# A change to a kernel

A Trainium2 kernel in raw Bass. Each change is traced through the code before it is run; then its result is given, and at the end why.

## The inputs

From the reference program:

~~~python
D_MODEL = 1024
BATCH = 1
SEQ = 512
DEPTH = 2
N_MIXERS = 2
N_ATTN_LAYERS = (DEPTH + 1) // 2
N_RWKV_LAYERS = DEPTH // 2
HEAD_DIM = 64
N_HEADS = D_MODEL // HEAD_DIM
N_META = 16
BLOCK = 128
D_FF = ((-(-8 * D_MODEL // 3)) + 255) // 256 * 256
DECAY_LORA = max(32, int(round(1.8 * D_MODEL ** 0.5 / 32)) * 32)
AAA_LORA = max(32, int(round(1.8 * D_MODEL ** 0.5 / 32)) * 32)
MV_LORA = max(32, int(round(1.3 * D_MODEL ** 0.5 / 32)) * 32)
GATE_LORA = max(32, int(round(0.6 * D_MODEL ** 0.8 / 32)) * 32)
RMS_EPS = 1e-6
GN_EPS = 64e-5
L2_EPS = 1e-12
kernel_name = 'hybrid_stickbreak_rwkv7_block'
_drawn_inputs = setup_inputs
def setup_inputs(seed: int = 0) -> dict:
    key = jax.random.key(seed)
    ks = jax.random.split(key, 32)
    D, H, N, F = D_MODEL, N_HEADS, HEAD_DIM, D_FF
    NA, NR = N_ATTN_LAYERS, N_RWKV_LAYERS
    def nrm(k, shape, scale):
        return jax.random.normal(k, shape, jnp.float32) * scale
    return {
        'x': nrm(ks[0], (BATCH, SEQ, D), 1.0),
        'meta_tokens': nrm(ks[1], (N_META, D), 1.0),
        'attn_norm': 1.0 + nrm(ks[2], (NA, D), 0.05),
        'w_qkv': nrm(ks[3], (NA, D, 3 * D), D ** -0.5),
        'w_o_attn': nrm(ks[4], (NA, D, D), D ** -0.5),
        'rwkv_norm': 1.0 + nrm(ks[5], (NR, D), 0.05),
        'rwkv_mu': jax.random.uniform(ks[6], (NR, 6, D), jnp.float32),
        'w_rkv': nrm(ks[7], (NR, 3, D, D), D ** -0.5),
        'w_o_rwkv': nrm(ks[8], (NR, D, D), D ** -0.5),
        'w0': jax.random.uniform(ks[9], (NR, D), jnp.float32, minval=-6.5, maxval=-1.5),
        'w1': nrm(ks[10], (NR, D, DECAY_LORA), D ** -0.5),
        'w2': nrm(ks[11], (NR, DECAY_LORA, D), DECAY_LORA ** -0.5),
        'a0': nrm(ks[12], (NR, D), 0.1),
        'a1': nrm(ks[13], (NR, D, AAA_LORA), D ** -0.5),
        'a2': nrm(ks[14], (NR, AAA_LORA, D), AAA_LORA ** -0.5),
        'v0': 1.0 + nrm(ks[15], (NR, D), 0.1),
        'v1': nrm(ks[16], (NR, D, MV_LORA), D ** -0.5),
        'v2': nrm(ks[17], (NR, MV_LORA, D), MV_LORA ** -0.5),
        'g1': nrm(ks[18], (NR, D, GATE_LORA), D ** -0.5),
        'g2': nrm(ks[19], (NR, GATE_LORA, D), GATE_LORA ** -0.5),
        'k_k': 0.85 + nrm(ks[20], (NR, D), 0.05),
        'k_a': 1.0 + nrm(ks[21], (NR, D), 0.05),
        'r_k': nrm(ks[22], (NR, H, N), 0.1),
        'ln_x_w': 1.0 + nrm(ks[23], (NR, D), 0.05),
        'ln_x_b': nrm(ks[24], (NR, D), 0.01),
        'ffn_norm': 1.0 + nrm(ks[25], (DEPTH, D), 0.05),
        'w_ffn_in': nrm(ks[26], (DEPTH, D, 2 * F), D ** -0.5),
        'w_ffn_out': nrm(ks[27], (DEPTH, F, D), F ** -0.5),
        'final_norm': 1.0 + nrm(ks[28], (D,), 0.05),
    }
def setup_inputs(seed=0):
    import zlib
    import numpy as np
    out = dict(_drawn_inputs(seed))
    spreads = {}
    factors = {'w1': 2.951,
     'w2': 2.902,
     'a0': 3.776,
     'v0': 72.452,
     'k_k': 2.712,
     'ln_x_w': 2.853,
     'ln_x_b': 8.0,
     'v1': 2.739,
     'v2': 2.753}
    for name, (base, spread) in spreads.items():
        noise = np.random.default_rng([zlib.crc32(name.encode()), seed]).standard_normal(out[name].shape)
        drawn = base * np.exp(spread * noise) if base else spread * noise
        out[name] = jnp.asarray(drawn.astype(out[name].dtype))
    for name, factor in factors.items():
        out[name] = (out[name] * factor).astype(out[name].dtype)
    return out
~~~

## The kernel

This version passes the check below. Parts that the changes do not touch are left out, as marked.

~~~python
import math
import concourse.bass as bass
from concourse import mybir
from concourse.alu_op_type import AluOpType as ALU
from contextlib import ExitStack
F32 = mybir.dt.float32
F32R = mybir.dt.float32r
BF16 = mybir.dt.bfloat16
ACT = mybir.ActivationFunctionType
ds = bass.ds
P = 128
D = 1024
T = 528
# ... lines 14 to 26 left out
C = 64
CHUNKS = -(-T // C)
TP = CHUNKS * C
# ... lines 30 to 98 left out
def split_lo(k, j, kt):
    k.nc.vector.tensor_tensor(k.w_lo[j][:, 0:kt, :], k.raw[j][:, 0:kt, :],
                              k.w_hi[j][:, 0:kt, :].bitcast(F32), ALU.subtract).then_inc(k.lo_ready[j].h, 1)
# ... lines 102 to 135 left out
class Attention:
# ... lines 137 to 288 left out
    def vector(self, dve):
# ... lines 290 to 294 left out
        def low(m):
            dve.wait_ge(self.xh_r.h, m + 1)
            nc.vector.scalar_tensor_tensor(k.x_lo[:, m, :], k.res[:, m, :], gain(m), k.x_hi[:, m, :].bitcast(F32), ALU.mult,
                                           ALU.subtract).then_inc(self.xl_r.h, 1)
# ... lines 299 to 327 left out
        def rest_low(p, hp):
            n = 4 * p + 2 * hp + 1
            dve.wait_ge(self.rhi_r.h, n + 1)
            nc.vector.tensor_tensor(self.part(b.rest_lo[hp], 1), self.part(b.rest[hp], 1),
                                    self.part(b.rest_hi[hp], 1).bitcast(F32), ALU.subtract).then_inc(self.rlo_far.h, 1)
# ... lines 333 to 342 left out
        def sums_low(p, hp):
            dve.wait_ge(self.shi_r.h, 2 * p + hp + 1)
            nc.vector.tensor_tensor(b.sum_lo[hp][:], b.rest[hp][:, 512:SCORES], b.sum_hi[hp][:].bitcast(F32),
                                    ALU.subtract).then_inc(self.slo_r.h, 1)
# ... lines 347 to 367 left out
        for p in range(PAIRS):
# ... lines 369 to 400 left out
            nc.vector.tensor_tensor(b.o_lo[:, p, 0:META], k.psg[:, 1, 0:META], b.o_hi[:, p, 0:META].bitcast(F32), ALU.subtract)
            nc.vector.tensor_tensor(b.o_lo[:, p, META:T], k.psg[:, 0, :], b.o_hi[:, p, META:T].bitcast(F32),
                                    ALU.subtract).then_inc(self.olo_r.h, 1)
            if not last:
                evict(3 * p + 4, 1)
    def gpsimd(self, pool):
# ... lines 407 to 439 left out
        for p in range(PAIRS):
            for hp in range(2):
                n = 4 * p + 2 * hp
                pool.wait_ge(self.rhi_r.h, n + 1)
                nc.gpsimd.tensor_tensor(self.part(b.rest_lo[hp], 0), self.part(b.rest[hp], 0),
                                        self.part(b.rest_hi[hp], 0).bitcast(F32), ALU.subtract).then_inc(self.rlo_near.h, 1)
# ... lines 446 to 457 left out
    def tensor(self, pe, out):
# ... lines 459 to 470 left out
        def products(i, t, c):
            j, out = i % 2, self.banks(i)[c]
            hi, lo = k.x_hi[:, t, c * HALF:c * HALF + HALF], k.x_lo[:, t, c * HALF:c * HALF + HALF]
            for n, (w, x) in enumerate(((k.w_hi[j], hi), (k.w_hi[j], lo), (k.w_lo[j], hi))):
                done = mm(out, w[:, t, :], x, start=t == 0 and n == 0, stop=t == KT - 1 and n == 2)
            if t == KT - 1:
                done.then_inc(self.half_d.h if c == 0 else k.unit_done[j].h, 1)
        def half(i, c, tiles=range(KT)):
# ... lines 479 to 483 left out
            for t in tiles:
                products(i, t, c)
# ... lines 486 to 563 left out
        for t in range(KT + lag):
            if t + ROWS_AHEAD < KT:
                turn(t + ROWS_AHEAD)
            if t < KT:
                pe.wait_ge(self.xl_r.h, t + 1)
                products(0, t, 0)
                products(0, t, 1)
# ... lines 571 to 573 left out
            if t >= lag:
                products(1, t - lag, 0)
                products(1, t - lag, 1)
# ... lines 577 to 659 left out
    s.one, s.five, s.six, s.two = Reused(att.turn_d, 8), Reused(att.z_d, 16), Reused(att.later_d, 16), Reused(att.half_d, 24)
# ... lines 661 to 675 left out
    before = ((FIRST_PAIRS + 1) // 2, FIRST_PAIRS // 2)[pair_set(q)]
# ... lines 677 to 679 left out
    def at(name, shape, offset, dt=F32):
# ... lines 681 to 717 left out
class Mlp:
# ... lines 719 to 763 left out
    def third_low(self, dve):
        k, u = self.k, self.u0 + 2
        dve.wait_ge(k.hi_ready[0].h, u // 2 + 1)
        k.nc.vector.tensor_tensor(self.b.third_lo[:], k.raw[0][:, 0:KT, :], self.b.third_hi[:].bitcast(F32), ALU.subtract)\
# ... lines 768 to 1032 left out
    def low_raw(self, dve, q):
        p = self.b.sets[pair_set(q)]
        self.wait_of(dve, self.s.high_a, q)
        self.k.nc.vector.tensor_tensor(p.lo[:], self.raw(q)[:, 0:3].rearrange("p a t c -> p (a t) c"), p.hi[:].bitcast(F32),
                                       ALU.subtract).then_inc(self.s.low_a.h, 1)
    def low_sums(self, dve, q, which):
# ... lines 1039 to 1041 left out
        self.k.nc.vector.tensor_tensor(p.s_lo[:, part], p.s[:, part], p.s_hi[:, part].bitcast(F32), ALU.subtract)\
# ... lines 1043 to 1049 left out
        same = raw[:, 3:4].to_broadcast([P, 2, KQ, P])
# ... lines 1051 to 1083 left out
    def middle_low(self, dve, c):
        dve.wait_ge(self.mh_r.h, c + 1)
        self.k.nc.vector.tensor_tensor(self.b.mid_lo[:, c % FHALF, self.t0:T], self.b.up[c % 2][:, self.t0:T],
                                       self.b.mid_hi[:, c % FHALF, self.t0:T].bitcast(F32), ALU.subtract).then_inc(self.ml_r.h, 1)
    def input_sum(self, dve, i):
# ... lines 1089 to 1093 left out
        if i in (1, 2):
            dve.wait_ge(s.t.h, s.t.at(4 * self.n + i))
            out, a, x = ((b.ts[:, 1], b.ts[:, 0], b.xq[:, 3]), (b.ts[:, 3], b.ts[:, 1], b.xq[:, 2]))[i - 1]
            self.k.nc.vector.scalar_tensor_tensor(out, a, -1.0, x, ALU.mult, ALU.subtract).then_inc(s.t.h, 1)
        else:
            out, a, x = (b.ts[:, 0], b.xq[:, 0], b.xq[:, 1]) if i == 0 else (b.ts[:, 2], b.xq[:, 3], b.xq[:, 1])
            self.k.nc.vector.tensor_tensor(out, a, x, ALU.subtract).then_inc(s.t.h, 1)
    def low_input(self, dve, i):
# ... lines 1102 to 1104 left out
        self.k.nc.vector.tensor_tensor(q[1], q[2], q[0].bitcast(F32), ALU.subtract).then_inc(s.bl.h, 1)
# ... lines 1106 to 1110 left out
    def vector(self, dve, b):
# ... lines 1112 to 1129 left out
        def low(m):
            dve.wait_ge(self.xh_r.h, m + 1)
            nc.vector.scalar_tensor_tensor(b.x_lo[:, m, self.t0:T], k.res[:, m, self.t0:T], self.gain(m),
                                           b.x_hi[:, m, self.t0:T].bitcast(F32), ALU.mult,
                                           ALU.subtract).then_inc(self.xl_r.h, 1)
# ... lines 1135 to 1485 left out
    def tensor(self, pe, b):
# ... lines 1487 to 1492 left out
        def products(i, rows, x_hi, x_lo, count):
            for c in range(len(self.spans)):
                for t in rows:
                    done = self.part(pe, i, t, x_hi, x_lo, count, c)
            return done
        self.first.finish(pe, self)
        for m in range(3, KT):
            u = begin(m)
            products(m, range(KT), b.o_hi, b.o_lo, KT).then_inc(k.unit_done[u % 2].h, 1)
# ... lines 1502 to 1506 left out
        for i in range(KT, KT + 2 * PLAIN):
# ... lines 1508 to 1519 left out
            else:
                products(i, range(KT), b.x_hi, b.x_lo, KT).then_inc(k.unit_done[u % 2].h, 1)
# ... lines 1522 to 1566 left out
        k, (at, size) = self.k, self.spans[c]
# ... lines 1568 to 1671 left out
        self.nc, self.at, self.end = nc, at, end
# ... lines 1673 to 1676 left out
        at = -(-self.at // 32) * 32
        assert at + size <= self.end, name
        self.at = at + size
# ... lines 1680 to 1687 left out
class Front:
# ... lines 1689 to 1725 left out
    def small_lo(self, dve, n):
        r, width = self.r, self.widths[n]
        dve.wait_ge(self.small_r.h, 2 * n + 1)
        self.k.nc.vector.tensor_tensor(by_width(r.small_lo[n][:], width), repeated(r.small_raw[n], width),
                                       by_width(r.small_hi[n][:].bitcast(F32), width), ALU.subtract).then_inc(self.small_r.h, 1)
# ... lines 1731 to 1781 left out
    def low_half(self, dve, m, c):
        hi, lo = self.dest(m)
        dve.wait_ge(self.hi_r.h, KT * c + m + 1)
        self.k.nc.vector.tensor_tensor(lo[:, self.cols(c)], self.r.tmp[m][:, self.cols(c)], hi[:, self.cols(c)].bitcast(F32),
                                       ALU.subtract).then_inc((self.odd_r if m % 2 else self.even_r).h, 1)
# ... lines 1787 to 1797 left out
    def weights_lo(self, dve, i):
        k, j = self.k, (self.u0 + i) % 2
        if i == V2:
            dve.wait_ge(k.hi_ready[j].h, (self.u0 + i) // 2 + 1)
            k.nc.vector.tensor_tensor(k.w_hi[j][C:P, 0:KT, :], k.raw[j][C:P, 0:KT, :],
                                      k.w_hi[j][C:P, 0:KT, :].bitcast(F32), ALU.subtract).then_inc(k.lo_ready[j].h, 1)
            return
        if i in self.narrow:
            width = self.narrow[i]
            dve.wait_ge(k.hi_ready[j].h, (self.u0 + i) // 2 + 1)
            k.nc.vector.tensor_tensor(by_width(k.w_lo[j][:, 0:KT, :], width), repeated(k.raw[j][:, 0:KT, :], width),
                                      by_width(k.w_hi[j][:, 0:KT, :].bitcast(F32), width), ALU.subtract)\
# ... lines 1810 to 1831 left out
    def low(self, eng, n):
        hi, lo = self.dest(n)
        eng.wait_ge(self.hi_r.h, KT + n + 1)
        eng.tensor_tensor(lo, self.r.tmp[n % AHEAD][:], hi.bitcast(F32), ALU.subtract)\
# ... lines 1836 to 2027 left out
    def vector(self, dve):
# ... lines 2029 to 2036 left out
        def v_evict(m):
            first, out = r.kk_in[:, m, PAD:TP], r.vv[:, m, PAD:TP]
            self.wait_freed(dve, V_UNITS[m] if m else V2)
            nc.vector.tensor_tensor(first, first, out, ALU.subtract).then_inc(self.v_step.h, 1)
# ... lines 2041 to 2045 left out
        def hidden_low(index, rank, ps, done):
            dve.wait_ge(self.hid_h.h, index + 1)
            for at in range(rank, P, 2 * rank):
                part = r.hid_s[at:at + rank, :].rearrange("p (a b) -> p a b", a=2)
                last = nc.vector.tensor_tensor(part, ps[at:at + rank], part.bitcast(F32), ALU.subtract)
# ... lines 2051 to 2059 left out
        def square_low(m):
            q = m % 2
            dve.wait_ge(self.sq_r.h, m + 1)
            nc.vector.tensor_tensor(r.sq_lo[q][:], r.sq[q][:], r.sq_hi[q][:].bitcast(F32), ALU.subtract)\
# ... lines 2064 to 2113 left out
        nc.vector.tensor_tensor(r.hid_s[C:P, :], r.hid[C:P, :], r.hid_s[C:P, :].bitcast(F32), ALU.subtract)\
# ... lines 2115 to 2164 left out
        nc.vector.tensor_tensor(r.n_split[low, :], r.n16[low, :], r.n_split[low, :].bitcast(F32),
                                ALU.subtract).then_inc(self.norm_r.h, 1)
# ... lines 2167 to 2170 left out
        nc.vector.tensor_tensor(r.ghid_lo, r.ghid[:, 0, :], r.ghid_hi[:, 0, :].bitcast(F32), ALU.subtract)
        for at in (G_REST, 3 * G_REST):
            part = slice(at, at + G_REST)
            nc.vector.tensor_tensor(r.ghid_hi[part, 1, :], r.ghid[part, 1, :], r.ghid_hi[part, 1, :].bitcast(F32), ALU.subtract)
# ... lines 2175 to 2196 left out
        at = VECTORS.index(('mu', 0))
# ... lines 2198 to 2425 left out
def chunk_stage(k, r, g2, wo):
    nc = k.nc
    with ExitStack() as tmp:
# ... lines 2429 to 2487 left out
        def steps(eng, step):
            for c in range(CHUNKS):
                step(c, c + 1, c % 2, c + 1 < CHUNKS)
        res_in, g_in, g_split, gate_d, gate_r = (
# ... lines 2492 to 2499 left out
        def sync(sp):
# ... lines 2501 to 2536 left out
            sp.dma_start(r.g_raw[:, 0, :, :], g2.src(0, 0)).then_inc(g_in.h, 16)
            for at in range(0, P, G_REST):
                sp.dma_start(r.g_raw[at:at + G_REST, 1, :, :], g2.src(0, 1)).then_inc(g_in.h, 16)
            keep_low(2)
            sp.wait_ge(inv_in.h, 64)
            for n in range(CHUNKS):
                if 1 < n < CHUNKS - 1:
# ... lines 2544 to 2549 left out
            sp.wait_ge(quad.h, 2 * CHUNKS)
# ... lines 2551 to 2555 left out
        def scalar(act):
# ... lines 2557 to 2576 left out
            def end_decay(n, p):
                nc.scalar.activation(w_end[p][:], r.gs[:, :, ds(n * C + C - 1, 1)], ACT.Exp,
                                     scale=DECAY).then_inc(wend_r.h, 1)
            def gate_out(c):
                act.wait_ge(gate_d.h, c + 1)
                nc.scalar.activation(chunk(r.gs, c), gate_ps.rearrange("p (m c) -> p m c", c=C), ACT.Copy)\
                    .then_inc(gate_r.h, 1)
            def av_out(n, p):
                act.wait_ge(av_d.h, n + 1)
                nc.scalar.activation(av[p][:], a_ps, ACT.Copy).then_inc(av_r.h, 1)
            def step(c, n, q, prep):
                p = 1 - q
                if c + 3 < CHUNKS and c:
                    lower(c + 3)
                if prep:
                    keys_turned(n, p)
                if 0 < c < CHUNKS - 4:
                    decays(c + 4)
                if c + 4 == CHUNKS:
                    act.wait_ge(scaled_p.h, CHUNKS)
                    nc.scalar.activation(bk[(CHUNKS - 1) % 3][:, :, 0, :], chunk(r.kk_in, CHUNKS - 1), ACT.Copy).then_inc(bk_r.h, 1)
                if prep:
                    values_turned(n, p)
                if not prep:
                    act.wait_ge(dx_d.h, level_count(c, 1))
                    unit_hi(k, act, u0, KT)
                act.wait_ge(u_d.h, c + 1)
                nc.scalar.activation(uv[q][C:P, :, :], u_ps[C:P].rearrange("p b (m c) -> p (b m) c", c=C),
                                     ACT.Copy).then_inc(u_r.h, 1)
                if prep:
                    if c > 0:
                        act.wait_ge(state_r.h, c)
                    end_decay(n, p)
                if not prep:
                    unit_hi(k, act, u0 + 1, KT)
                if c:
                    act.wait_ge(y_d.h, c)
                    nc.scalar.activation(chunk(r.xn, c), wy_ps, ACT.Copy).then_inc(y_r.h, 1)
                if c == 0:
                    lower(3)
                    decays(4)
                if prep:
                    act.wait_ge(t_d.h, level_count(n, 1))
                    nc.scalar.activation(quarter[:], t_ps, ACT.Copy).then_inc(quarter_r.h, 1)
                if prep:
                    gate_out(c)
                    av_out(n, p)
            decays(1)
            lower(0)
            keys_turned(0, 0)
            values_turned(0, 0)
            decays(2)
            lower(1)
            lower(2)
            decays(3)
            end_decay(0, 0)
            act.wait_ge(g_in.h, (1 + P // G_REST) * 16)
            nc.scalar.activation(r.g_hi[:], r.g_raw[:], ACT.Copy).then_inc(g_split.h, 1)
            av_out(0, 0)
            steps(act, step)
        def gpsimd(pool):
            def products(n):
                pool.wait_ge(exps.h, n + 1)
                if n >= 3:
                    pool.wait_ge(quad.h, 2 * (n - 2))
                nc.gpsimd.tensor_tensor(bk[n % 3][:, :, 1, :], chunk(r.aa, n), ch.w_inv[:], ALU.mult)
                nc.gpsimd.tensor_tensor(chunk(r.kk_in, n), chunk(r.kk_in, n), ch.w_inv[:], ALU.mult).then_inc(scaled_p.h, 1)
            pool.wait_ge(scaled_v.h, 1)
            front_evicted(pool)
            nc.gpsimd.memset(xt[0][:], 0.0).then_inc(zero_r.h, 1)
            products(1)
            for t in lane_x:
                nc.gpsimd.memset(t[:], 0.0).then_inc(zero_r.h, 1)
            pool.wait_ge(zero_r.h, 3)
            for t in lane_x:
                nc.gpsimd.memset(t[:, 0:W * (W + 1)].rearrange("l (i s) -> l i s", s=W + 1)[:, :, 0:1], 1.0)\
                    .then_inc(zero_r.h, 1)
            nc.gpsimd.memset(ch.state[:], 0.0).then_inc(zero_r.h, 1)
            nc.gpsimd.memset(turned, 0.0).then_inc(zero_r.h, 1)
            products(2)
# ... lines 2657 to 2663 stand in the diff
                dve.wait_ge(exps.h, n + 1)
                nc.vector.tensor_tensor(chunk(r.xn, n), chunk(r.xn, n), ch.w_ext[:, :, 0:C], ALU.mult)
                nc.vector.tensor_tensor(chunk(r.rr, n), chunk(r.rr, n), ch.w_ext[:, :, 1:C + 1], ALU.mult)\
                    .then_inc(scaled_v.h, 1)
            stepped = [0]
            def lane_done(op):
                op.then_inc(lane_step.h, 1)
                stepped[0] += 1
                dve.wait_ge(lane_step.h, stepped[0])
            def block_products(n, w):
                x, many = lane_x[n % 2], W // (2 * w)
                m = lane_m[:].rearrange("l a b c -> l (a b c)")[:, 0:many * w ** 3]
                t = lane_t[:].rearrange("l a b -> l (a b)")[:, 0:many * w * w]
                low21, x11 = blocks(lane_low[n % 2], w, w, 0), blocks(x, w, 0, 0)
                x22, out = blocks(x, w, w, w), blocks(x, w, w, 0)
                parts = m.rearrange("l (g i j c) -> l g i j c", g=many, i=w, j=w)
                sums = t.rearrange("l (g c j) -> l g c j", g=many, c=w)
                def rows_by(a):
                    return a.rearrange("l i (o c) -> l i o c", o=1).broadcast_to([LANES, w, w, w])
                def cols_by(a):
                    return a.rearrange("l c (o j) -> l o j c", o=1).broadcast_to([LANES, w, w, w])
                for g in range(many):
                    last = nc.vector.tensor_tensor(parts[:, g], rows_by(low21[:, g]), cols_by(x11[:, g]), ALU.mult)
                lane_done(last)
                lane_done(nc.vector.tensor_reduce(out=t, in_=m.rearrange("l (o c) -> l o c", c=w), op=ALU.add, axis=mybir.AxisListType.X))
                for g in range(many):
                    last = nc.vector.tensor_tensor(parts[:, g], rows_by(x22[:, g]), cols_by(sums[:, g]), ALU.mult)
                lane_done(last)
                return nc.vector.tensor_reduce(out=out, in_=parts, op=ALU.add, axis=mybir.AxisListType.X, negate=True)
            def small_blocks(n):
                if n == 0:
                    dve.wait_ge(zero_r.h, 7)
                elif n > 1:
                    dve.wait_ge(inv_out.h, 32 * (n - 1))
                dve.wait_ge(lane_in.h, 16 * (n + 1))
                l, x = lane_low[n % 2], lane_x[n % 2]
                t = lane_t[:].rearrange("l a b -> l (a b)")
                pair, x_pair = blocks(l, 1, 1, 0), blocks(x, 1, 1, 0)
                lane_done(nc.vector.tensor_scalar(x_pair[:, :, :, 0], pair[:, :, :, 0], -1.0, None, ALU.mult))
                low21, out = blocks(l, 2, 2, 0), blocks(x, 2, 2, 0)
                x10, x32 = blocks(x, 2, 0, 0)[:, :, 1, 0:1], blocks(x, 2, 2, 2)[:, :, 1, 0:1]
                part = t[:, 0:8].rearrange("l (g i) -> l g i", i=2)
                nc.vector.tensor_scalar(out[:, :, :, 1], low21[:, :, :, 1], -1.0, None, ALU.mult)
                lane_done(nc.vector.tensor_tensor(part, low21[:, :, :, 1], x10.broadcast_to([LANES, 4, 2]), ALU.mult))
                lane_done(nc.vector.scalar_tensor_tensor(out[:, :, :, 0], low21[:, :, :, 0], -1.0, part, ALU.mult, ALU.subtract))
                lane_done(nc.vector.tensor_tensor(part, out[:, :, 0, :], x32.broadcast_to([LANES, 4, 2]), ALU.mult))
                lane_done(nc.vector.tensor_tensor(out[:, :, 1, :], out[:, :, 1, :], part, ALU.add))
                lane_done(block_products(n, 4))
            def last_blocks(n):
                block_products(n, 8).then_inc(inv_r.h, 1)
                dve.wait_ge(inv_r.h, 2 * n + 1)
                nc.vector.tensor_copy(square(lane_xt[n % 2]), square(lane_x[n % 2]).rearrange("l i j -> l j i")).then_inc(inv_r.h, 1)
            def next_t(n):
                dve.wait_ge(t_d.h, level_count(n, 0))
                mask = ch.cross[:].rearrange("p (o g w) -> p o g w", o=1, w=W)
                nc.vector.tensor_tensor(block_cols_of_pairs(turned, W, 1), t_ps.rearrange("p m (g w) -> p m g w", w=W),
                                        mask.broadcast_to([P, KT, HC // W, W]), ALU.mult).then_inc(t_r.h, 1)
            def next_xt(n, p, e):
                dve.wait_ge(dx_d.h, level_count(n, e))
                if e == 1:
                    for rows in (slice(0, HC), slice(C, C + HC)):
                        part = xt[p][rows, :, HC:C]
                        last = nc.vector.tensor_tensor(part, part, dt_ps[rows, :, :], ALU.subtract)
                    last.then_inc(xt_r.h, 1)
                else:
                    part = block_cols_of_pairs(xt[p][:], W, 1)
                    nc.vector.tensor_tensor(part, part, dt_ps.rearrange("p m (g w) -> p m g w", w=W),
                                            ALU.subtract).then_inc(xt_r.h, 1)
            def next_xs(n, p):
                nc.vector.tensor_tensor(xs[p][:, :, 0:W], xs[p][:, :, 0:W], dx_ps[:, :, 0:W], ALU.subtract)\
                    .then_inc(xs_r.h, 1)
            quad_ps = pair_ps.rearrange("p b (m c) -> p b m c", c=2 * C)
            def masks(mask):
                rows, _ = mask.shape
                return mask.rearrange("p (o a c) -> p o a c", o=1, a=1).broadcast_to([rows, 2, KT // 2, C])
            def pairs(half):
                return slice(half * KT // 2, (half + 1) * KT // 2)
            def keys(n, half):
                dve.wait_ge(quad.h, 2 * n + half + 1)
                done = nc.vector.tensor_tensor(akm[0:C, :, :].rearrange("p (b m) c -> p b m c", b=2)[:, :, pairs(half), :],
                                               quad_ps[0:C, :, :, C:2 * C], masks(ch.strict[0:C, :]), ALU.mult)
                if n == 0:
                    done.then_inc(arm_r.h, 1)
            def reads(n, p, half):
                if n == 0:
                    return
                nc.vector.tensor_tensor(arm[p][:].rearrange("p (b m) c -> p b m c", b=2)[:, :, pairs(half), :],
                                        quad_ps[:, :, :, 0:C], masks(ch.incl[:]), ALU.mult).then_inc(arm_r.h, 1)
            def grow(q, c):
                dve.wait_ge(s_d.h, c + 1)
                nc.vector.tensor_tensor(ch.state[:], ch.state[:], s_ps, ALU.add).then_inc(s_step.h, 1)
                dve.wait_ge(s_step.h, c + 1)
                dve.wait_ge(wend_r.h, c + 1)
                nc.vector.tensor_tensor(ch.state[:], ch.state[:], w_end[q][:].broadcast_to([P, KT, C]),
                                        ALU.mult).then_inc(state_r.h, 1)
            def first_step(n, p, q):
                keys(n, 0)
                reads(n, p, 0)
                products(3)
                keys(n, 1)
                reads(n, p, 1)
                grow(q, 0)
# ... lines 2766 to 2777 stand in the diff
            def step(c, n, q, prep):
                p = 1 - q
                dve.wait_ge(av_r.h, c + 1)
                if c:
                    dve.wait_ge(w_d.h, c)
                    nc.vector.scalar_tensor_tensor(wt[:], wy_ps, -1.0, av[q][:], ALU.mult, ALU.subtract)\
                        .then_inc(wt_r.h, 1)
                else:
                    nc.vector.tensor_scalar(wt[:], av[q][:], -1.0, None, ALU.mult).then_inc(wt_r.h, 1)
                    first_step(n, p, q)
                    return
                if not prep:
                    for j in range(2):
                        unit_lo(k, dve, u0 + j, KT)
                if prep:
                    next_t(n)
                if c + 2 < CHUNKS:
                    last_blocks(c + 2)
                if prep:
                    next_xt(n, p, 0)
                    next_xs(n, p)
                    grow(q, c)
                    keys(n, 0)
                    reads(n, p, 0)
                if c + 4 < CHUNKS:
                    products(c + 4)
                if prep:
                    keys(n, 1)
                    reads(n, p, 1)
                    next_xt(n, p, 1)
                if c + 3 < CHUNKS:
                    small_blocks(c + 3)
            products(1)
            keys(0, 0)
            products(2)
            small_blocks(0)
            last_blocks(0)
            keys(0, 1)
            small_blocks(1)
            last_blocks(1)
            steps(dve, step)
        def tensor(pe):
            mm = nc.tensor.matmul
            def settle():
                pe.sem_inc(settled.h, 1)
            def keep(count):
                for i in range(count):
                    mm(k.psg[:, 0, HALF_BANK:2 * HALF_BANK], r.ghid_hi[:, 0, 0:P],
                       r.ghid_hi[:, 0, HALF_BANK:2 * HALF_BANK], start=True, stop=True)
            def l_products(n):
                wait_scaled(pe, n)
                if n > 3:
                    pe.wait_ge(quarter_r.h, n - 3)
                if n:
                    pe.wait_ge(low_r.h, n)
                settle()
                for h, m, rows in heads:
                    last = mm(l_ps[rows, m, :], r.xn[rows, m, n * C:n * C + C], bk[n % 3][rows, m, 1, :],
                              start=True, stop=True)
                last.then_inc(lps.h, 1)
            def wait_keys(n):
                wait_scaled(pe, n)
                if n:
                    pe.wait_ge(bk_r.h, n)
            def turn_bk(n):
                if n:
                    pe.wait_ge(arm_r.h, 2 * n)
                wait_keys(n)
                for m in range(KT):
                    last = nc.tensor.transpose(pair_ps[:, m // 4, (m % 4) * P:(m % 4) * P + P],
                                               bk[n % 3][:, m, :, :].rearrange("p a c -> p (a c)"), k.ident[:])
                last.then_inc(tb_d.h, 1)
            def turn_v(n):
                pe.wait_ge(bkt_r.h, n + 1)
                settle()
                for m in range(KT):
                    last = nc.tensor.transpose(pair_ps[0:C, m // 4, (m % 4) * P:(m % 4) * P + P],
                                               r.vv[:, m, n * C:n * C + C], k.ident[:])
                last.then_inc(tv_d.h, 1)
            def quads(n, half):
# ... lines 2858 to 2870 left out
                if n:
                    pe.wait_ge(xs_r.h, n)
                settle()
                for h, m, rows in heads:
                    last = mm(a_ps[rows, m, :], akm[0:C, at(h), :], uv[p][0:C, at(h), :], start=True, stop=True)
                last.then_inc(av_d.h, 1)
            def times_x(n, p, e):
                if e == 0:
                    pe.wait_ge(inv_in.h, 64 * (n + 2))
                    pe.wait_ge(low_r.h, min(n + 3, CHUNKS))
                else:
                    pe.wait_ge(xt_r.h, level_count(n, 0))
                    pe.wait_ge(t_r.h, n)
                settle()
                for h, m, rows in heads:
                    to = across(rows)
                    if e:
                        last = mm(t_ps[to.start:to.start + HC, m, :], low[n % 3][rows, m, 0:HC], xt[p][rows, m, HC:C],
                                  start=True, stop=True)
                    else:
                        last = mm(t_ps[to, m, :].rearrange("p (g w) -> p g w", w=W), low[n % 3][rows, m, :],
                                  block_cols(xt[p][rows, m, :], W, 1), start=True, stop=True)
                last.then_inc(t_d.h, 1)
            def x_times(n, p, e):
                if e:
                    pe.wait_ge(quarter_r.h, n)
                    pe.wait_ge(xs_r.h, n)
                else:
                    pe.wait_ge(t_r.h, n)
                settle()
                for m in range(KT):
                    for h, _, rows in heads[2 * m:2 * m + 2]:
                        at_x = across(rows)
                        if e:
                            low_rows, at_x = slice(rows.start, rows.start + HC), slice(at_x.start, at_x.start + HC)
                            last = mm(dt_ps[low_rows, m, :], xs[p][at_x, m, 0:HC], quarter[at_x, m, :], start=True, stop=True)
                        else:
                            last = mm(dt_ps[rows, m, :].rearrange("p (g w) -> p g w", w=W), xs[p][at_x, m, :],
                                      block_cols(turned[at_x, m, :], W, 1), start=True, stop=True)
                    if e == 0:
                        for h, _, rows in heads[2 * m:2 * m + 2]:
                            at_x = across(rows)
                            last = mm(dx_ps[at_x, m, 0:W], turned[at_x, m, :], xs[p][at_x, m, 0:W], start=True, stop=True)
                last.then_inc(dx_d.h, 1)
            def chain_w(c, q):
                pe.wait_ge(state_r.h, c)
                if c > 1:
                    pe.wait_ge(y_r.h, c - 1)
                settle()
                for h, m, rows in heads:
                    done = mm(wy_ps[rows, m, :], r.xn[rows, m, c * C:c * C + C], ch.state[rows, m, :], start=True, stop=True)
                done.then_inc(w_d.h, 1)
            def chain_u(c, q):
                pe.wait_ge(wt_r.h, c + 1)
                if c:
                    pe.wait_ge(xt_r.h, level_count(c, 1))
                    pe.wait_ge(s_step.h, c)
                    pe.wait_ge(gate_r.h, c)
                else:
                    pe.wait_ge(inv_in.h, 128)
                settle()
                for h, m, rows in heads:
                    last = mm(u_ps[C:P, h % 2, m * C:m * C + C], xt[q][rows, m, :], wt[rows, m, :], start=True,
                              stop=True)
                last.then_inc(u_d.h, 1)
            def y_state(c):
                for h, m, rows in heads:
                    mm(wy_ps[rows, m, :], ch.state[rows, m, :], r.rr[rows, m, c * C:c * C + C], start=m == 0, stop=True,
                       skip_group_check=True)
            def chain_y(c, q):
                pe.wait_ge(u_r.h, c + 1)
                for h, m, rows in heads:
                    last = mm(wy_ps[rows, m, :], uv[q][:, at(h), :], arm[q][:, at(h), :], start=False, stop=True,
                              skip_group_check=True)
                last.then_inc(y_d.h, 1)
            def chain_s(c, q):
                pe.wait_ge(u_r.h, c + 1)
                for h, m, rows in heads:
                    last = mm(s_ps[rows, m, :], bkt[q][:].rearrange("p m a c -> p m (a c)")[:, m, rows],
                              uv[q][:, at(h), :], start=True, stop=True)
# ... lines 2951 to 2957 stand in the diff
                   skip_group_check=True).then_inc(gate_d.h, 1)
            def step(c, n, q, prep):
                p = 1 - q
                if c == 0:
                    turn_bk(n)
                    keep(8)
                    turn_v(n)
                    keep(8)
                    quads(n, 0)
                    chain_u(c, q)
                    quads(n, 1)
                    chain_s(c, q)
                    l_products(3)
                    keep(8)
                    times_x(n, p, 0)
                    x_times(n, p, 0)
                else:
                    if c + 3 < CHUNKS:
                        l_products(c + 3)
                    if prep:
                        turn_bk(n)
                    chain_w(c, q)
                    if prep:
                        times_x(n, p, 0)
                        turn_v(n)
                    chain_u(c, q)
                    y_state(c)
                    if prep:
                        x_times(n, p, 0)
                        chain_s(c, q)
                        quads(n, 0)
                    chain_y(c, q)
                if prep:
                    times_x(n, p, 1)
                    if c:
                        quads(n, 1)
                    x_times(n, p, 1)
                    gate(c)
                    a_v(n, p)
            pe.wait_ge(k.pads.h, 16)
            front_evicted(pe)
            l_products(0)
            turn_bk(0)
            keep(8)
            turn_v(0)
            l_products(1)
            quads(0, 0)
            quads(0, 1)
            l_products(2)
            keep(44)
            a_v(0, 0)
            steps(pe, step)
        stage = State()
        stage.y_r, stage.quad, stage.zero_r, stage.res_in = y_r, quad, zero_r, res_in
        stage.load_res = load_res
        stage.sync = sync
        stage.scalar = scalar
        stage.gpsimd = gpsimd
        stage.vector = vector
        stage.tensor = tensor
        return stage
def rwkv_arrays(k):
    names = ('r', 'k', 'v', 'w', 'a', 'g')
    r = State()
    r.mus = {n: vcol(k, 'mu', i) for i, n in enumerate(names)}
    r.heads, r.omka, r.omu = k.heads, k.omka, k.omu
    r.ch = State()
    r.ch.mk = k.sem("chunk_masks")
    r.ch.incl, r.ch.strict, r.ch.cross = k.incl, k.strict, k.cross
    area = Area(k.nc, k.high_base, SBUF_END)
    r.base = area.at = -(-area.at // 32) * 32
    r.rows = area.tile("rows", [P, 6, KT, TP])
    r.gs, r.aa, r.rr, r.xn, r.vv, r.kk_in = (r.rows[:, n] for n in range(6))
    r.free = area.at
    first = Area(k.nc, r.free, SBUF_END)
    r.ch.exps = k.sem("c_exps")
    r.ch.scaled_v, r.ch.scaled_p = k.sem("c_scaled_v"), k.sem("c_scaled_p")
    r.ch.w_ext, r.ch.w_inv = first.tile("w_ext", [P, KT, C + 1]), first.tile("w_inv", [P, KT, C])
    r.ch.bk0 = first.tile("bk0", [P, KT, 2, C])
    r.first_end = first.at
# ... lines 3038 to 3067 left out
    r.g_raw = k.nc.alloc_sbuf_tensor_at("g2_raw", [P, 2, KT, P], F32, offset=k.res_base)
    r.g_lo = k.nc.alloc_sbuf_tensor_at("g2_lo", [P, KT, P], F32R, offset=k.res_base)
    r.g_hi = k.nc.alloc_sbuf_tensor_at("g2_hi", [P, 2, KT, P], F32R, offset=k.res_base + 8 * KT * P)
# ... lines 3071 to 3076 left out
class Output:
# ... lines 3078 to 3112 left out
    def vector(self, dve):
# ... lines 3114 to 3132 left out
        def low(m):
            dve.wait_ge(self.xh_r.h, m + 1)
            nc.vector.tensor_tensor(k.x_lo[:, m, META:T], self.fin[m % 2], k.x_hi[:, m, META:T].bitcast(F32), ALU.subtract)\
                .then_inc(self.xl_r.h, 1)
        dve.wait_ge(self.chunks.quad.h, 2 * CHUNKS)
# ... lines 3138 to 3161 left out
    def tensor(self, pe, out):
# ... lines 3163 to 3185 left out
        pe.wait_ge(self.chunks.y_r.h, CHUNKS - 1)
# ... lines 3187 to 3212 left out
~~~

## The check

Each version is built for the chip and then run in the instruction-level simulator with its race detector on. The run must end, and the outputs must be finite and agree with the reference within bounds. A version can fail by a data race, a semaphore race, a deadlock, NaN or inf, wrong values, a read of memory that it has not written, or a refusal by the build. The simulator fills memory that was never written with NaN and refuses most reads of bytes that still belong to an earlier tile.

## Change 1, to the kernel above

~~~diff
--- before.py
+++ after.py
@@ -2657,7 +2657,14 @@
             nc.gpsimd.tensor_scalar(r.center, k.heads[:], -1.0 / HD, None, ALU.mult).then_inc(zero_r.h, 1)
             pool.wait_ge(zero_r.h, 8)
             nc.gpsimd.tensor_tensor(r.center, r.center, k.ident[:], ALU.add).then_inc(zero_r.h, 1)
-            for n in range(3, CHUNKS):
+            products(3)
+            pool.wait_ge(g_split.h, 1)
+            nc.gpsimd.tensor_tensor(r.g_lo[:], r.g_raw[:, 0], r.g_hi[:, 0].bitcast(F32), ALU.subtract).then_inc(g_split.h, 1)
+            pool.wait_ge(g_split.h, 2)
+            nc.gpsimd.tensor_tensor(r.g_hi[C:P, 1], r.g_raw[C:P, 1], r.g_hi[C:P, 1].bitcast(F32),
+                                    ALU.subtract).then_inc(g_split.h, 1)
+            pool.wait_ge(g_split.h, 3)
+            for n in range(4, CHUNKS):
                 products(n)
         def vector(dve):
             def products(n):
@@ -2766,12 +2773,8 @@
                 small_blocks(2)
                 last_blocks(2)
                 next_t(n)
-                dve.wait_ge(g_split.h, 1)
-                nc.vector.tensor_tensor(r.g_lo[:], r.g_raw[:, 0], r.g_hi[:, 0].bitcast(F32), ALU.subtract)
                 next_xt(n, p, 0)
                 next_xs(n, p)
-                nc.vector.tensor_tensor(r.g_hi[C:P, 1], r.g_raw[C:P, 1], r.g_hi[C:P, 1].bitcast(F32),
-                                        ALU.subtract).then_inc(g_split.h, 1)
                 products(4)
                 next_xt(n, p, 1)
                 small_blocks(3)
@@ -2951,7 +2954,7 @@
                 last.then_inc(s_d.h, 1)
             def gate(m):
                 if m == 0:
-                    pe.wait_ge(g_split.h, 2)
+                    pe.wait_ge(g_split.h, 3)
                 for a, (w, x) in enumerate(((r.g_hi[:, 0], r.ghid_hi[:, 0]), (r.g_hi[:, 0], r.ghid_lo), (r.g_lo, r.ghid_hi[:, 0]))):
                     mm(gate_ps, w[:, m, :], x[:, META:T], start=a == 0, stop=False, skip_group_check=True)
                 mm(gate_ps, r.g_hi[:, 1, m, :], r.ghid_hi[:, 1, META:T], start=False, stop=True,
~~~

### Trace

1. The diff, hunk by hunk.
- Hunk 1 (GpSimd): `products(3)` is taken out of the loop. After it come `wait_ge(g_split.h, 1)`, the subtraction into `r.g_lo` (+1 on `g_split`), `wait_ge(g_split.h, 2)`, the in-place subtraction into `r.g_hi[C:P, 1]` (+1), and `wait_ge(g_split.h, 3)`. The loop now starts at 4. Touches `g_raw`, `g_lo`, `g_hi`, `g_split`.
- Hunk 2 (VectorE, `first_step`): removes `dve.wait_ge(g_split.h, 1)` and the same two subtractions, the second of which carried the +1.
- Hunk 3 (TensorE, `gate`): the wait at `m == 0` goes from 2 to 3.

2. Constants. `T = 528`, `C = 64`, so `CHUNKS = 9`. `D = 1024` over `P = 128` gives `KT = 8`. GpSimd runs `products` for 1, 2, 3, then 4 to 8, the same sequence as before, so `scaled_p` still reaches the same counts in the same order.

3. Bytes per partition, from `k.res_base`. `g_raw` is `[P, 2, KT, P]` F32: 2·8·128·4 = 8192 bytes, with `g_raw[:, 0]` at [0, 4096) and `g_raw[:, 1]` at [4096, 8192). `g_lo` is `[P, KT, P]` at the same offset: [0, 4096), exactly over `g_raw[:, 0]`. `g_hi` starts at `8 * KT * P` = 8192: `g_hi[:, 0]` at [8192, 12288), `g_hi[:, 1]` at [12288, 16384). No allocation changes.

4. Do the two new instructions touch each other's bytes? The first reads [0, 4096) and [8192, 12288) and writes [0, 4096), element on element. The second reads [4096, 8192) and [12288, 16384) on partitions 64 to 127 and writes [12288, 16384) there. The ranges are disjoint, and `pool.wait_ge(g_split.h, 2)` separates them in any case. The Trainium skill, "GPSIMD Engine Reference", warns that consecutive Pool instructions are no barrier between cores; each new instruction reads only the partitions it writes, and both are followed by a wait on their own completion.

5. Who writes the operands first? SP loads `g_raw` by DMA: one transfer for `[:, 0]` and `P // G_REST` for `[:, 1]`, each +16 on `g_in`. ScalarE waits `g_in >= (1 + P // G_REST) * 16`, the full count, then runs `activation(r.g_hi[:], r.g_raw[:], ACT.Copy).then_inc(g_split.h, 1)`. That writes all of `g_hi`. `pool.wait_ge(g_split.h, 1)` therefore follows the loads, the write of `g_hi`, and ScalarE's read of `g_raw[:, 0]`, which the write of `g_lo` overwrites. All reads are of written bytes.

6. The count on `g_split`. ScalarE gives 1, the first GpSimd instruction 2, the second 3. Can different increments meet a wait? The second increment issues only after value 1, the third only after value 2, so each value has one source. `pe.wait_ge(g_split.h, 3)` covers both subtractions, before `gate(0)` reads `r.g_hi[:, 0]`, `r.g_lo` and `r.g_hi[:, 1, m, :]`. `gate(1)` to `gate(7)` sit behind that wait on the TensorE queue. The printed code holds no other use of `g_split`.

7. Deadlock through the new GpSimd wait for 1? ScalarE's copy comes after `decays(1)`, `lower(0)`, `keys_turned(0, 0)`, `values_turned(0, 0)`, `decays(2)`, `lower(1)`, `lower(2)`, `decays(3)`, `end_decay(0, 0)`. The bodies of `decays` and `lower` are left out. `lower(2)` follows `l_products(2)`, which waits `wait_scaled(pe, 2)`; GpSimd's `products(2)` precedes the new wait. `decays(4)` comes in step 0, after the copy, so `exps >= 5` for `products(4)` already came after the copy in ScalarE's program. The loads on SP come before `keep_low(2)` and `sp.wait_ge(inv_in.h, 64)`; what precedes them is left out. A dependence of the copy on GpSimd's `products(4)` would have been a cycle already, since `products(4)` needs `decays(4)`. Beside the two subtractions, on which `gate(0)` waits (step 8), the new wait blocks only `products(4)` onward, so it closes no loop through these.

8. Deadlock through TensorE's wait for 3? The subtractions follow GpSimd's `products(3)`, which waits `exps >= 4` and `quad >= 2 * (3 - 2) = 2`. `exps >= 4` comes from `decays(3)` in ScalarE's prologue. `quad >= 2` comes from `quads(0, 0)` and `quads(0, 1)` in TensorE's prologue. `gate(0)` is near the end of step 0, after `l_products(3)`, which itself waits `wait_scaled(pe, 3)`. Nothing the subtractions need lies behind `gate(0)`.

9. Neighbours on GpSimd. Before: `products(3)` touches `bk[0]`, `r.aa`, `r.kk_in`, `ch.w_inv`. After: `products(4)` touches `bk[1]` and the same rows. `r.rows` and `w_inv` lie in the area from `k.high_base`, the gate weights at `k.res_base`. `products(4)` keeps its own waits, `exps >= 5` and `quad >= 4`; `products(8)` keeps `exps >= 9` and `quad >= 12`. Only their timing moves.

10. What went with the removed VectorE block? One wait, `g_split >= 1`, which ordered later VectorE work after ScalarE's prologue up to the copy. The work after it has its own waits: `next_xt` on `dx_d`, `products(4)` on `exps >= 5`, `small_blocks(3)` on `inv_out` and `lane_in`, step 1 on `av_r` and `w_d`. `next_xs` stays directly behind `next_xt(n, p, 0)` and its `dx_d` wait. `w_end[0]` is read in `grow(q, 0)` under `wend_r`, ahead of the removed lines. None of these needs the dropped wait.

11. Later reuse of the bytes at `k.res_base`. `load_res` is left out. The last readers of those bytes are the `gate` matmuls, which follow `g_split >= 3`, so anything ordered after `gate_d` or `gate_r` is also ordered after both GpSimd writes.

12. Legality of the operands. All are in SBUF, so GpSimd's lack of PSUM access is not touched. Both inputs and the output start on the same partition, 0 or 64; partitions 64 to 127 are the native slices of cores 4 to 7. The outputs `g_lo` and `g_hi` are F32R. Whether GpSimd may write F32R, the Trainium skill does not say. The attention stage has `nc.gpsimd.tensor_tensor(self.part(b.rest_lo[hp], 0), ..., self.part(b.rest_hi[hp], 0).bitcast(F32), ALU.subtract)`, a GpSimd low-part write of the same form; the declared dtype of `rest_lo` is left out. This point stays slightly open, with no printed line against it.

13. Values. The operands, the order of subtraction and `ALU.subtract` are identical. `g_hi[C:P, 1]` is read as the high part and replaced by the remainder once, since the VectorE copy of the instruction is gone. Each element is read before its own write.

14. Weighing. No fault is shown by the printed lines. The riskiest new access is the write of `r.g_lo` over `r.g_raw[:, 0]`, against ScalarE's read of those bytes and TensorE's later read: `pool.wait_ge(g_split.h, 1)` closes the first, `pe.wait_ge(g_split.h, 3)` the second. The remaining doubt is a build refusal of the F32R output on GpSimd. The version is expected to pass.

Verdict before the run: it passes the check (chance of passing: 88 in 100).

### Result

The version passed the check.

## Why change 1 passed

A near version failed with a data race:

~~~text
RaceCondition: Serialization hazard (Pool instruction with Q7 core 0 reading SBUF partitions 64-79 then Pool instruction with Q7 core 4 reading SBUF partitions 64-79): the earlier instruction is Pool instruction #107 and engine Pool is only synchronized with Pool instructions through #106 when the current instruction issues; two Q7 cores both reading, or both writing, the same 16 SBUF partitions at the same time can corrupt data and hang the Pool engine (seen on trn2 hardware). Make the Pool engine wait for the earlier instruction's completion before it issues the current one.
Earlier instruction:
[cut]
~~~

From that version to this one:

~~~diff
--- before.py
+++ after.py
@@ -2664,4 +2664,5 @@
             nc.gpsimd.tensor_tensor(r.g_hi[C:P, 1], r.g_raw[C:P, 1], r.g_hi[C:P, 1].bitcast(F32),
                                     ALU.subtract).then_inc(g_split.h, 1)
+            pool.wait_ge(g_split.h, 3)
             for n in range(4, CHUNKS):
                 products(n)
~~~

The weak place is the GpSimd queue around the subtraction into `r.g_hi[C:P, 1]`, the one new instruction whose operands start at partition 64, between instructions that span all 128. `pool.wait_ge(g_split.h, 2)` guards it from the front. `pool.wait_ge(g_split.h, 3)` guards it from behind: `products(4)` issues only after it completes.

The near version lacks that last wait and fails. The rule comes from the message: two Q7 cores may not both read, or both write, the same 16 partitions at once, so the engine must wait for the earlier instruction's completion. The message names partitions, not shared bytes. Pool instruction #107, with core 0 reading partitions 64-79, is likely that subtraction. The current instruction, with core 4 on 64-79, is likely the first `tensor_tensor` of `products(4)`. Its waits on `exps` and `quad` say nothing about #107. In the kernel before the change this subtraction ran on VectorE.

The message says such overlap can corrupt data and hang the Pool engine, as seen on trn2 hardware; the simulator pass settles nothing about the chip.

The trace in hindsight. The forecast was right, but the deciding hazard was missed. Step 14 ranked the `r.g_lo` overwrite riskiest. Step 4 noted waits after both new instructions, yet argued from bytes, and step 9 never credited `pool.wait_ge(g_split.h, 3)`.

Step 9: "Only their timing moves" is false; `products(4)` depends on that wait.
Step 12: "partitions 64 to 127 are the native slices of cores 4 to 7" is false; the cores are counted from the operand's start partition, which puts this instruction's partitions 64-79 on core 0.

Byte ranges and semaphore counts recount correctly. The pass settles that the build accepts F32R output on GpSimd and that no deadlock arises. Steps 7, 11 and 12 rested on left-out lines.

To carry over. When a change puts on GpSimd an instruction that starts at a partition other than 0, check that the queue waits for completion before it and after it wherever the neighbour on that side has another Q7 core reading, or writing, the same 16 partitions as it does, even where the two share no bytes.
